# Three-block network with mixers, cross-attention and top-k mixture-of-experts layers

A Trainium2 kernel in Tile, and a series of changes to it. Each change is traced through the code, then its result is given.

The kernel keeps 256 tokens of width 1024 in SBUF and takes them through two mixer and cross-attention blocks and one second-kind block, each with a 16-expert MoE. Large tiles rotate through a few shared tags, `t8` with 9 slots, `raw` with 7 and `hl` with 6 in SBUF, and `y` and `r` with 4 each in PSUM. In each MoE the normalised tokens are split into `xsh` and `xsl`, `Dm` marks the token for every expert slot, and `gather` multiplies them into `XG` for four experts at a time; `up` then reads `XG` and the expert weights. Most expert weights arrive by DMA on the sync queue, some of them ahead through `preload`. Data dependences and slot reuse are ordered by the framework, `mmp` and `flip` keep their PE instructions in program order, and `after` adds order on one engine.

## The inputs

The reference program's inputs, by name, type and shape:

~~~text
x: float32 [1, 256, 1024]
mem: float32 [1, 256, 1024]
w_in: float32 [2, 1024, 2576]
w_a2: float32 [2, 16, 256]
b_a: float32 [2, 256]
gla_norm_g: float32 [2, 512]
w_s: float32 [2, 4, 128, 128]
b_s: float32 [2, 4, 128]
sgu_ln_g: float32 [2, 512]
sgu_ln_b: float32 [2, 512]
w_out: float32 [2, 1024, 1024]
wq_x: float32 [2, 1024, 1024]
wk_x: float32 [2, 1024, 1024]
wv_x: float32 [2, 1024, 1024]
wo_x: float32 [2, 1024, 1024]
w_router: float32 [1024, 16]
b_router: float32 [16]
w_gate: float32 [2, 16, 1024, 512]
w_up: float32 [2, 16, 1024, 512]
w_down: float32 [2, 16, 512, 1024]
ln_g: float32 [2, 3, 1024]
ln_b: float32 [2, 3, 1024]
p_2: float32 [1, 1, 256, 256]
mix_norm_g_2: float32 [1, 1024]
w_in_2: float32 [1, 1024, 6160]
conv_w_2: float32 [1, 4, 1536]
conv_b_2: float32 [1, 1536]
dt_bias_2: float32 [1, 16]
a_log_2: float32 [1, 16]
d_skip_2: float32 [1, 16]
ssd_norm_g_2: float32 [1, 1024]
w_out_a_2: float32 [1, 512, 1024]
w_out_b_2: float32 [1, 1024, 1024]
w_out_2: float32 [1, 1024, 1024]
ffn_norm_g_2: float32 [1, 1024]
w_rg_2: float32 [1, 1024, 4]
b_rg_2: float32 [1, 4]
w_re_2: float32 [1, 1024, 16]
b_re_2: float32 [1, 16]
w_gate_2: float32 [1, 16, 1024, 512]
w_up_2: float32 [1, 16, 1024, 512]
w_down_2: float32 [1, 16, 512, 1024]
w_ple_proj_2: float32 [1, 256, 1024]
w_ple_gate_2: float32 [1, 1024, 1024]
final_norm_g_2: float32 [1024]
~~~

## The kernel

This version passes the check below. Parts that the changes do not touch are left out, as marked.

~~~python
from contextlib import nullcontext
import concourse.bass as bass
import concourse.tile as tile
from concourse import mybir
F32 = mybir.dt.float32
F32R = mybir.dt.float32r
I32 = mybir.dt.int32
BF16 = mybir.dt.bfloat16
AF = mybir.ActivationFunctionType
OP = mybir.AluOpType
AX = mybir.AxisListType
PSUM = bass.MemoryType.PSUM
T = 256
D = 1024
KT = D // 128
NE = 16
CAP = 64
ALPHA = 4.0 ** 0.25
NEG = -1.0e30
class Net:
    def __init__(self, tc, aps, cap=CAP, fallback=True, layers=2, bufs=(7, 6, 9, 2), flex=(4, 5, 4), late=2,
                 hp=("ln", "xm"), ao=1, plat=6, an=((2, 4), (3, 5), 3)):
        self.hp = hp
        self.ao = ao
        self.plat = plat
        self.an = an
        self.late = late
        self.flex = flex
        self.early = {}
        self.ready = {}
        self.due = []
        self.bufs = bufs
        self.layers = layers
        self.tc, self.nc, self.a = tc, tc.nc, aps
        self.cap = cap
        self.fallback = fallback
    def t8(self, name, shape=None, dtype=F32):
        return self.sb.tile(shape or [128, 2, 1024], dtype, tag="t8", name=name, bufs=self.NT8)
    def s2(self, name, shape, dtype=F32):
        return self.sb.tile(shape, dtype, tag="s2", name=name, bufs=6)
    def sm(self, name, shape, dtype=F32, bufs=2):
        return self.sb.tile(shape, dtype, tag=name, name=name, bufs=bufs)
    def const(self, name, shape, dtype=F32):
        return self.sb.tile(shape, dtype, tag="c_" + name, name=name, bufs=1)
    def acc(self, shape, name="acc"):
        return self.ps.tile(shape, F32, tag="y", name=name, bufs=4)
    def rp(self, shape, name="rp"):
        return self.ps.tile(shape, F32, tag="r", name=name, bufs=4)
    def mm(self, out, l, r, start, stop):
        return self.nc.tensor.matmul(out, lhsT=l, rhs=r, start=start, stop=stop, skip_group_check=True)
    def pin(self, ins):
        self.tc.keep_in_program_order(ins)
        return ins
    def mmp(self, *a):
        return self.pin(self.mm(*a))
    def flip(self, out, a):
        return self.pin(self.nc.tensor.transpose(out, a, self.ident))
    def tt(self, out, a, b, op):
        return self.nc.vector.tensor_tensor(out, a, b, op=op)
    def mul(self, out, a, b):
        return self.tt(out, a, b, OP.mult)
    def add(self, out, a, b):
        self.tt(out, a, b, OP.add)
    def stt(self, out, a, s, b, op0, op1, **k):
        return self.nc.vector.scalar_tensor_tensor(out, a, s, b, op0=op0, op1=op1, **k)
    def ts(self, out, a, s1, s2, op0, op1=None):
        if op1 is None:
            return self.nc.vector.tensor_scalar(out, a, s1, None, op0=op0)
        return self.nc.vector.tensor_scalar(out, a, s1, s2, op0=op0, op1=op1)
    def act(self, out, a, f, **k):
        return self.nc.scalar.activation(out, a, f, **k)
    def cp(self, out, a):
        return self.nc.scalar.activation(out, a, AF.Copy)
    def rsqrt(self, out, v, eps, scale=1.0, near=False):
        n = v.shape[-1]
        (self.nc.vector if near else self.nc.gpsimd).tensor_scalar(out, v, scale, eps, op0=OP.mult, op1=OP.add)
        self.nc.gpsimd.tensor_tensor(out, out, self.mhalf[:, :n], op=OP.pow)
    def bcast(self, ap1, n):
        return bass.AP(tensor=ap1.tensor, offset=ap1.offset, ap=[[0, 128], [1, n]])
    def setup(self):
        nc = self.nc
        self.ident = self.const("ident", [128, 128])
        self.mhalf = self.const("mhalf", [128, 16])
        d = self.jp = self.s2("jp", [128, 128])
        nc.gpsimd.iota(d, pattern=[[1, 128]], base=0, channel_multiplier=-1,
                       allow_small_or_imprecise_dtypes=True)
        self.ts(self.ident, d, 0.0, None, OP.is_equal)
        nc.vector.memset(self.mhalf, -0.5)
    def setup1(self):
# ... lines 90 to 98 left out
        self.upb = self.const("upb", [128, 128], BF16)
        self.ts(self.upb, d, 0.0, None, OP.is_gt)
        self.oneb = self.const("oneb", [128, 128], BF16)
        nc.vector.memset(self.oneb, 1.0)
        self.ts(self.upinc, d, 0.0, None, OP.is_ge)
        self.ts(self.later, d, 0.0, 1.0 / 16.0, OP.is_lt, OP.mult)
        nc.vector.memset(self.later[64:128, 0:64], 0.0)
        nc.vector.memset(self.half, 0.0)
        nc.vector.memset(self.half[0:64, 0:1], 1.0 / 16.0)
        nc.vector.memset(self.half[64:128, 1:2], 1.0 / 16.0)
        self.side = self.const("side", [128, 2])
        self.ts(self.side, self.half, 16.0, None, OP.mult)
        self.i2 = self.const("i2", [128, 64])
        self.add(self.i2, self.ident[:, 0:64], self.ident[:, 64:128])
        nc.gpsimd.iota(self.iot, pattern=[[1, CAP]], base=1, channel_multiplier=0,
                       allow_small_or_imprecise_dtypes=True)
        if self.cap < CAP:
            nc.vector.memset(self.iot[:, self.cap:], -1.0)
        scr = self.s2("scr", [128, 128])
        self.stt(scr[:, 0:64], self.i2, 1.0, self.iot, OP.mult, OP.mult, accum_out=self.slot)
        e = self.s2("e4", [128, 4, 4])
        nc.gpsimd.iota(e, pattern=[[-1, 4], [1, 4]], base=0, channel_multiplier=0,
                       allow_small_or_imprecise_dtypes=True)
        self.ts(self.tri4, e, 0.0, -1.0e-37, OP.is_lt, OP.mult)
    def load(self, W, k0, segs, nk=4):
        n = sum(s[1] for s in segs)
        raw = self.sb.tile([128, nk, n], F32, tag="raw", name="raw", bufs=self.NRAW)
        o = 0
        for c0, w in segs:
            self.tc.keep_in_program_order(self.nc.sync.dma_start(
                raw[:, :, o:o + w], W[k0 * 128:(k0 + nk) * 128, c0:c0 + w].rearrange("(k p) f -> p k f", p=128)))
            o += w
        return raw
    def piece(self, W, k0, segs, nk=4):
        key = W.tensor.name, W.offset, k0, segs[0][0]
        if key in self.ready:
            return self.ready.pop(key)
        raw = self.early.pop(key, None)
        if raw is None:
            raw = self.load(W, k0, segs, nk)
        n = raw.shape[-1]
        gr = self.GR if n <= 512 else 1
        out = []
        for j in range(0, nk, gr):
            hl = self.sb.tile([128, 2, gr, n], F32R, tag="hl", name="whl", bufs=self.NHL)
            self.split(hl[:, 0], hl[:, 1], raw[:, j:j + gr])
            out += [(hl[:, 0, i], hl[:, 1, i]) for i in range(gr)]
        return out
    def ahead(self, split, items):
        for i, (W, k0, segs, nk) in enumerate(items):
            key = W.tensor.name, W.offset, k0, segs[0][0]
            if i < split:
                self.ready[key] = self.piece(W, k0, segs, nk)
            else:
                self.early[key] = self.load(W, k0, segs, nk)
    def preload(self, i, Wg, Wu, Wd):
        n = self.flex[i]
        self.rooms = ["t8"] * n + ["raw"] * self.NRAW + ["hl"] * self.NHL + ["vec"]
        self.loaded = 0
        todo = [(w, e, h) for p in range(2) for w in (0, 1) for h in range(2) for e in (2 * p, 2 * p + 1)]
        self.experts = {}
        for key in todo[:self.NRAW + n]:
            self.experts[key] = self.expert_load((Wg, Wu, Wd), *key)
    def expert_load(self, W, w, e, h):
        if self.loaded < len(self.rooms):
            room = self.rooms[self.loaded]
        else:
            m = (self.loaded - len(self.rooms)) % (self.NRAW + self.NHL)
            room = "raw" if m < self.NRAW else "hl"
        self.loaded += 1
        k, f = (8, 512) if w < 2 else (4, 1024)
        n = {"raw": self.NRAW, "hl": self.NHL, "t8": self.NT8, "vec": 1}[room]
        raw = self.sb.tile([128, k // 2, f], F32, tag=room, name="we", bufs=n)
        self.tc.keep_in_program_order(self.nc.sync.dma_start(
            raw, W[w][e].rearrange("(p k) f -> p k f", k=k)[:, h * (k // 2):(h + 1) * (k // 2), :]))
        return raw
    def expert(self, W, w, e, h):
        key = w, e, h
        return self.experts.pop(key) if key in self.experts else self.expert_load(W, w, e, h)
    def split(self, hi, lo, src):
        self.cp(hi, src)
        return self.tt(lo, src, hi.bitcast(F32), OP.subtract)
    def urgent(self, what):
        return self.tc.high_priority() if what in self.hp else nullcontext()
    def after(self, ins):
        return self.tc.issue_after(ins) if ins else nullcontext()
    def proj(self, x, W, segs, tok=(), feat=(), kt=KT):
        xh, xl = x
        A = {(tt, i): self.acc([128, n]) for i, (c, n) in enumerate(tok) for tt in range(2)}
        Fp = [self.acc([128, 2, T], "facc") for _ in range((len(feat) + 1) // 2)]
        nk = min(kt, 4 if sum(s[1] for s in segs) <= 512 else 2)
        for kh in range(kt // nk):
# ... lines 191 to 211 left out
    def transpose_split(self, src, kt=KT, name="xT"):
        r = self.t8(name + "h", [128, kt, T], F32R), self.t8(name + "l", [128, kt, T], F32R)
        with self.urgent("ts"):
            for c in range(kt // 4):
                for tt in range(2):
                    self.turn(r, src, tt, c)
        return r
    def vec(self, aps):
        v = self.sb.tile([128, 2, D], F32, tag="vec", name="vec", bufs=1)
        for i, a in enumerate(aps):
            n = 1
            for s in a.shape:
                n *= s
            self.nc.gpsimd.dma_start(v[:, i, :n], self.bcast(a, n))
        return v
    def layer_norm(self, x, l, i, at_once=False):
        nc = self.nc
        v = self.vec([self.a["ln_g"][l, i], self.a["ln_b"][l, i]])
        r = self.t8("xTh", [128, KT, T], F32R), self.t8("xTl", [128, KT, T], F32R)
        gb = self.cols[:, 0, i], self.cols[:, 1, i]
        tmp = {}
        def part(tt, c, A):
            with self.urgent("ln"):
                return steps(tt, c, A)
        def steps(tt, c, A):
# ... lines 237 to 239 left out
            st = tmp[tt]
            with self.after(tmp.get("first")):
                if at_once:
                    self.stt(o[c], o[c], ALPHA, A, OP.mult, OP.add, accum_out=st[:, 0, c:c + 1])
                else:
                    self.stt(o[c], o[c], ALPHA, A, OP.mult, OP.add)
                    nc.vector.bn_stats(st[:, c, :], o[c])
            if c == 0:
                return
            mv = self.sm("mv", [128, 2])
            rs = self.sm("rs", [128, 1])
            if at_once:
                self.ts(mv[:, 0:1], st[:, 0, 0:1], st[:, 0, 1:2], -1.0 / D, OP.add, OP.mult)
                tmp["first"] = self.ts(mv[:, 1:2], mv[:, 0:1], 0.03125, None, OP.mult).ins
                ss = self.sm("ss", [128, 1])
                self.act(r[1][:, :, tt * 128:(tt + 1) * 128], x[:, tt, :].rearrange("p (a b) -> p a b", a=KT), AF.Square,
                         scale=0.03125, bias=mv[:, 1:2], accum_out=ss)
                self.rsqrt(rs, ss, 1e-5)
            else:
                nc.vector.bn_aggr(mv, st)
                self.rsqrt(rs, mv[:, 1:2], 1e-5)
            for c in range(2):
                self.ts(o[c], o[c], mv[:, 0:1], rs, OP.add if at_once else OP.subtract, OP.mult)
                self.turn(r, x, tt, c, gb)
            def rest():
                self.mul(x[:, tt, :], x[:, tt, :], v[:, 0, :])
                self.add(x[:, tt, :], x[:, tt, :], v[:, 1, :])
            self.due.append(rest)
        return part, r
    def before_moe(self, x, rw, v, mean, keep, got):
        nc = self.nc
        w, G, B, n = rw
        xs = [self.t8(i, None, F32R) for i in ("xsh", "xsl")]
        lg = self.sm("lg", [128, 40], bufs=1)[:, :2 * n].rearrange("p (t n) -> p t n", t=2)
        mv, q, st, rs, nr = {}, {}, {}, {}, {}
        def views(tt):
            z = x[:, tt, :] if mean else keep[:, tt, :]
            return [z] + [z.rearrange("p (j k) -> p k j", k=KT)] + \
                [i[:, tt, :].rearrange("p (k j) -> p k j", k=KT) for i in xs]
        def normal(tt):
            z = views(tt)[0]
            if mean:
                self.act(z, x[:, tt, :], AF.Identity, scale=rs[tt], bias=nr[tt])
            else:
                self.act(z, x[:, tt, :], AF.Copy, scale=rs[tt])
        def high(tt):
            _, z, h, _ = views(tt)
            return self.cp(h, z).ins
        def low(tt):
            _, z, h, o = views(tt)
            nc.gpsimd.tensor_tensor(o, z, h.bitcast(F32), op=OP.subtract)
        def finish(tt):
            self.mul(x[:, tt, :], x[:, tt, :], v[:, 0, :])
            self.add(x[:, tt, :], x[:, tt, :], v[:, 1, :])
        def part(tt, c, A):
            with self.urgent("bm"):
                return steps(tt, c, A)
        def steps(tt, c, A):
            o = x[:, tt, c * 512:(c + 1) * 512]
            if c == 0:
                st[tt] = self.sm("st", [128, 2, 6])
                q[tt] = self.acc([128, n], "q")
            if mean:
                self.stt(o, o, ALPHA, A, OP.mult, OP.add)
            else:
# ... lines 305 to 308 left out
                kk = 4 * c + j
                nc.tensor.transpose(p[:, j, :], x[:, tt, kk * 128:(kk + 1) * 128], self.ident)
            self.cp(z, p)
            if mean:
                nc.vector.bn_stats(st[tt][:, c, :], o)
            for j in range(4):
                kk = 4 * c + j
                turned = self.mm(q[tt], z[:, j, :], w[:, kk, :], kk == 0, kk == KT - 1).ins
            if c == 0:
                if tt:
                    normal(0)
                    high(0)
                return
            rs[tt] = self.sm("rs", [128, 1])
            if mean:
                mv[tt] = self.sm("mv", [128, 2])
                nc.vector.bn_aggr(mv[tt], st[tt])
                self.rsqrt(rs[tt], mv[tt][:, 1:2], 1e-5, near=True)
            else:
                ss = self.sm("ss", [128, 1])
                self.act(xs[1][:, tt, :], x[:, tt, :], AF.Square, scale=0.03125, accum_out=ss)
                self.rsqrt(rs[tt], ss, 1e-6, near=True)
            p = q[tt]
            if mean:
                g = self.sm("lgt", [128, n])
                self.stt(g, G, mv[tt][:, 0:1], p, OP.mult, OP.add)
                p = g
                nr[tt] = self.sm("nr", [128, 1])
                self.stt(nr[tt], mv[tt][:, 0:1], -1.0, rs[tt], OP.mult, OP.mult)
            self.stt(lg[:, tt, :], p, rs[tt], B, OP.mult, OP.add)
            if tt == 0:
                return turned
            low(0)
            normal(1)
        def second(exp):
            with self.after(exp):
                h = high(1)
            low(1)
            if exp:
                with self.after(h):
                    self.warm()
        got.extend((lg, xs, second, (lambda: [finish(t) for t in range(2)]) if mean else None))
        return part
    def gain_cols(self, g, b=None):
        c = self.sm("gc", [128, 2, KT], bufs=1)
        for i, a in enumerate((g, b)):
            if a is not None:
                self.nc.gpsimd.dma_start(c[:, i, :], a.rearrange("(p k) -> p k", k=KT))
        return c[:, 0], c[:, 1] if b is not None else None
    def norm_cols(self, l):
        r = self.s2("lnr", [48, 128])
        for i, n in enumerate(("ln_g", "ln_b")):
            self.nc.gpsimd.dma_start(r[24 * i:24 * i + 24], self.a[n][l].rearrange("n (k p) -> (n k) p", p=128))
        p = self.rp([128, 48], "lnp")
        self.nc.tensor.transpose(p, r, self.ident[0:48, 0:48])
        c = self.sm("lnc", [128, 2, 3, KT], bufs=1)
        self.cp(c, p.rearrange("p (a n k) -> p a n k", a=2, n=3))
        return c
    def turn(self, r, x, tt, c, gb=None):
        p = self.rp([128, 4, 128], "trp")
        for j in range(4):
            kk = 4 * c + j
            last = self.nc.tensor.transpose(p[:, j, :], x[:, tt, kk * 128:(kk + 1) * 128], self.ident)
        o = [t[:, 4 * c:4 * c + 4, tt * 128:(tt + 1) * 128] for t in r]
        if gb:
            t = self.s2("t32", [128, 4, 128])
            for j in range(4):
                g, b = (v[:, 4 * c + j:4 * c + j + 1] for v in gb)
                if j % 2:
                    self.ts(t[:, j, :], p[:, j, :], g, b, OP.mult, OP.add)
                else:
                    self.act(t[:, j, :], p[:, j, :], AF.Identity, scale=g, bias=b)
            self.anchor = self.split(o[0], o[1], t).ins
        elif len(o) == 2:
            self.split(o[0], o[1], p)
        else:
            return last.ins, self.cp(o[0], p).ins
    def rms_norm(self, x, g, out, v=None, tts=(0, 1)):
        if v is None:
            v = self.vec([g])
        for tt in tts:
            ss = self.sm("ss", [128, 1])
            o = out[:, tt, :]
            self.act(o, x[:, tt, :], AF.Square, accum_out=ss)
            rs = self.sm("rs", [128, 1])
            self.rsqrt(rs, ss, 1e-6, 1.0 / D)
            self.stt(o, x[:, tt, :], rs, v[:, 0, :], OP.mult, OP.mult)
        return out
    def proj_full(self, x, W, done, meanwhile=None):
        A = {(tt, c): self.acc([128, 512]) for tt in range(2) for c in range(2)}
        last, early = [None] * 5, None
        for k0 in (0, 4):
            w = [self.piece(W, k0, [(c * 512, 512)]) for c in range(2)]
            if k0 and meanwhile:
                meanwhile()
            for i in range(4):
                tt, c = (i // 2, i % 2) if k0 else (i % 2, i // 2)
                for j, (hi, lo) in enumerate(w[c]):
                    kk, s = k0 + j, slice(tt * 128, (tt + 1) * 128)
                    with self.after(last[i] if kk >= KT - self.late else None):
                        self.mm(A[tt, c], x[0][:, kk, s], hi, kk == 0, False)
# ... lines 410 to 418 left out
    def flush(self):
        for f in self.due:
            with self.tc.issue_after(self.anchor):
                f()
        self.due = []
    def mixer1(self, xT, l, mid=None):
        nc, a = self.nc, self.a
        W = a["w_in"][l]
# ... lines 427 to 430 left out
        v2 = self.sb.tile([128, 4, 512], F32, tag="vec", name="v2", bufs=1)
# ... lines 432 to 472 left out
        A, _ = self.proj(xT, W, [(512, 512)], tok=[(0, 512)])
# ... lines 474 to 477 left out
        A, _ = self.proj(xT, W, [(1024, 512)], tok=[(0, 512)])
# ... lines 479 to 483 left out
        for i, c0 in enumerate((2064, 1552)):
            A, _ = self.proj(xT, W, [(c0, 512)], tok=[(0, 512)])
# ... lines 486 to 502 left out
        S = self.sb.tile([128, 2, 2, 128], F32, tag="m", name="S", bufs=1)
# ... lines 504 to 536 left out
        wsT = self.sb.tile([128, 4, 128], F32, tag="m", name="wsT", bufs=1)
# ... lines 538 to 550 left out
    def mem_load(self):
        mem = self.t8("mem")
        self.nc.gpsimd.dma_start(mem, self.a["mem"][0].rearrange("(t p) d -> p t d", p=128))
        return mem
    def mem_T(self, mem=None):
        if mem is None:
            mem = self.t8("mem")
            self.nc.sync.dma_start(mem, self.a["mem"][0].rearrange("(t p) d -> p t d", p=128))
        return self.transpose_split(mem, name="mT")
    def mem_k(self, mT, l):
        kT = self.t8("kT", [128, 8, T])
        def step(c):
            _, Fp = self.proj(mT, self.a["wk_x"][l], [(c * 512, 512)], feat=[0, 128, 256, 384])
            for i in range(2):
                self.cp(kT[:, 4 * c + 2 * i:4 * c + 2 * i + 2, :], Fp[i])
        return kT, step
    def mem_v(self, mT, l):
        v = self.t8("v")
        def step(c):
            A, _ = self.proj(mT, self.a["wv_x"][l], [(c * 512, 512)], tok=[(0, 512)])
            for tt in range(2):
                self.cp(v[:, tt, c * 512:(c + 1) * 512], A[tt, 0])
        return v, step
    def xattn(self, xT, kv, l, after, meanwhile):
        nc, a = self.nc, self.a
        kT, v = kv[:2]
# ... lines 577 to 579 left out
        def query(c):
            _, Fp = self.proj(xT, a["wq_x"][l], [(c * 512, 512)], feat=[0, 128, 256, 384])
            with self.urgent("xq"):
                for i in range(2):
                    self.cp(qT[:, 4 * c + 2 * i:4 * c + 2 * i + 2, :], Fp[i])
# ... lines 585 to 658 left out
    def rank4(self, v, g, name):
        me = v[:, :, :, None].to_broadcast([128, g, 4, 4])
        ot = v[:, :, None, :].to_broadcast([128, g, 4, 4])
        d, c = self.s2("rkd", [128, g, 4, 4]), self.s2("rkc", [128, g, 4, 4], BF16)
        self.tt(d, ot, me, OP.subtract)
        self.tt(c, d, self.tri4[:, None, :, :].to_broadcast([128, g, 4, 4]), OP.is_gt)
        r = self.sm(name, [128, g, 4], bufs=1)
        self.nc.vector.tensor_reduce(r, c, axis=AX.X, op=OP.add)
        return r
    def best(self, v, e):
        g, n = v.shape[1:]
        m = self.sm("bmx", [128, 16])[:, :g]
        self.nc.vector.tensor_reduce(m, v, axis=AX.X, op=OP.max)
        self.tt(e, v, m[:, :, None].to_broadcast([128, g, n]), OP.subtract)
        return self.act(e, e, AF.Exp).ins
    def warm(self):
        self.act(self.sm("warm", [128, 1], bufs=1), self.mhalf[:, 0:1], AF.Silu)
    def route1(self, lg):
        e = self.sm("re", [128, 40], bufs=1)[:, :32].rearrange("p (t n) -> p t n", t=2)
        exp = self.best(lg, e)
        e8 = e.rearrange("p t (g e) -> p (t g) e", e=4)
        rk = self.rank4(lg.rearrange("p t (g e) -> p (t g) e", e=4), 8, "rk")
        m = self.sm("m8", [128, 8, 4], bufs=1)
        self.stt(m, rk, 2.0, e8, OP.is_lt, OP.mult)
# ... lines 683 to 685 left out
        gs = self.sm("gsel", [128, 2, 4])
        self.ts(gs, gr, 0.0, None, OP.is_equal)
        g8 = gs.rearrange("p t g -> p (t g)")[:, :, None].to_broadcast([128, 8, 4])
        sel = self.sm("sel", [128, 2, 16], BF16)
        self.stt(sel.rearrange("p t (g e) -> p (t g) e", e=4), rk, 2.0, g8, OP.is_lt, OP.mult)
        def weights():
            gate = self.sm("gate", [128, 2, 16], bufs=1)
            self.mul(gate, sel, e)
            den = self.sm("den", [128, 2])
            self.nc.vector.tensor_reduce(den, gate, axis=AX.X, op=OP.add)
            self.nc.vector.reciprocal(den, den)
            self.mul(gate, gate, den[:, :, None].to_broadcast([128, 2, 16]))
            return gate
        return sel, weights, exp
    def route2(self, lg):
        v = lg.rearrange("p t (g e) -> p (t g) e", e=4)
        rk = self.rank4(v, 10, "rk2").rearrange("p (t g) e -> p t g e", t=2)
        gs = self.sm("gsel", [128, 2, 4])
        self.ts(gs, rk[:, :, 0, :], 0.0, None, OP.is_equal)
        sel = self.sm("sel", [128, 2, 16], BF16)
        for tt in range(2):
            self.stt(sel[:, tt, :].rearrange("p (g e) -> p g e", e=4), rk[:, tt, 1:5, :], 2.0,
                     gs[:, tt, :, None].to_broadcast([128, 4, 4]), OP.is_lt, OP.mult)
        def weights():
            e = self.sm("re", [128, 40], bufs=1).rearrange("p (t n) -> p t n", t=2)
            with self.after(self.best(v, e.rearrange("p t (g e) -> p (t g) e", e=4))):
                self.warm()
            pw = self.sm("pw", [128, 2])
            self.nc.vector.tensor_reduce(pw, e[:, :, 0:4], axis=AX.X, op=OP.add)
            gate = self.sm("gate", [128, 2, 16], bufs=1)
            self.mul(gate, sel, e[:, :, 4:20])
            den = self.sm("den", [128, 2])
            self.nc.vector.tensor_reduce(den, gate, axis=AX.X, op=OP.add)
            self.mul(den, den, pw)
            self.nc.vector.reciprocal(den, den)
            self.mul(gate, gate, den[:, :, None].to_broadcast([128, 2, 16]))
            return gate
        return sel, weights, None
    def moe(self, lg, xs, second, finish, gc, route, Wg, Wu, Wd, fill, source):
        nc = self.nc
        gain, offset = gc
        W = Wg, Wu, Wd
        with self.urgent("rt"):
            sel, weights, exp = route(lg)
        second(exp)
        pp = self.rp([128, 2, 16], "pp")
        self.mm(pp[:, 0, :], self.upb, sel[:, 0, :], True, True)
        self.mm(pp[:, 1, :], self.oneb, sel[:, 0, :], True, False)
        self.mm(pp[:, 1, :], self.upb, sel[:, 1, :], False, True)
        pos = self.sm("pos", [128, 2, 16], bufs=1)
        self.stt(pos, pp, 1.0, sel, OP.add, OP.mult)
        Dm = self.t8("Dm", [128, 2, 16, 64], F32R)
        def slots(e, n, tts=slice(0, 2)):
            m = tts.stop - tts.start
            return self.tt(Dm[:, tts, e:e + n, :], self.iot[:, None, None, :].to_broadcast([128, m, n, 64]),
                    pos[:, tts, e:e + n, None].to_broadcast([128, m, n, 64]), OP.is_equal)
        XG = {}
        def gather(e, ks):
            if e >= NE:
                return
            if e not in XG:
                XG[e] = self.t8("XG", [128, KT, 4, 64])
            with self.urgent("ga"):
                ps = {k: self.rp([128, 2, 4, 64], "gath") for k in ks}
                for i in range(2):
                    for k, p in ps.items():
                        for kk in (k, k + 1):
                            for tt in range(2):
                                self.mmp(p[:, kk - k], xs[i][:, tt, kk * 128:(kk + 1) * 128], Dm[:, tt, e:e + 4, :],
                                         tt == 0 and i == 0 and kk == k, tt == 1 and i == 1)
                for k, p in ps.items():
                    for kk in (k, k + 1):
                        o, g = XG[e][:, kk], gain[:, kk:kk + 1]
                        if offset is None:
                            if kk % 2:
                                self.ts(o, p[:, kk - k], g, None, OP.mult)
                            else:
                                self.act(o, p[:, kk - k], AF.Copy, scale=g)
                        elif kk % 2:
                            self.ts(o, p[:, kk - k], g, offset[:, kk:kk + 1], OP.mult, OP.add)
                        else:
                            self.act(o, p[:, kk - k], AF.Identity, scale=g, bias=offset[:, kk:kk + 1])
        slots(0, 4, slice(0, 1))
        slots(0, 4, slice(1, 2))
        gather(0, (0, 2, 4, 6))
        for e in (4, 8, 12):
            last = slots(e, 4)
        gate = weights()
        if finish:
            with self.after(last.ins):
                finish()
        over = None
        if self.fallback:
            pp = self.rp([128, 16], "cnt")
            for tt in range(2):
                self.mm(pp, self.oneb, sel[:, tt, :], tt == 0, tt == 1)
            cm = self.sm("cm", [128, 1])
            nc.vector.tensor_reduce(cm, pp, axis=AX.X, op=OP.max)
            flag = self.sm("flag", [128, 1], I32)
            go = self.sm("go", [128, 2, 16], bufs=1)
            self.stt(go, pos, float(self.cap), gate, OP.is_gt, OP.mult)
            over = (flag, go)
        fill("head")
        gsl = self.sm("gsl", [128, 8])
        Y = {(tt, c): self.acc([128, 512], "ysum") for tt in range(2) for c in range(2)}
# ... lines 791 to 803 left out
        def up(i, w):
            p = self.rp([128, 512], "gu")
            g = XG[i // 2 * 4]
            for h in range(2):
                ws = [self.expert(W, w, 2 * i + s, h) for s in range(2)]
                for j in range(4):
                    kk = 4 * h + j
                    for s in range(2):
                        self.mmp(p[64 * s:64 * s + 64], g[:, kk, 2 * (i % 2) + s, :], ws[s][:, j, :],
                                 kk == 0, kk == KT - 1)
            return p
        H, DT, PS = {}, {}, {}
        def middle(pg, pu):
            t = self.t8("mid", [128, 3, 512])
            sg, h = t[:, 0], t[:, 1].rearrange("p (j q) -> p j q", j=4)
            self.act(sg, pg, AF.Silu)
            self.mul(h.rearrange("p j q -> p q j"), sg.rearrange("p (q j) -> p q j", j=4),
                     pu.rearrange("p (q j) -> p q j", j=4))
            return h, t[:, 2].rearrange("p (j q) -> p j q", j=4)
        def turned(i, h):
            pt = self.rp([128, 4, 128], "gut")
            for j in range(4):
                self.flip(pt[:, j, :], h[0][:, j, :])
            H[i] = h[1]
            self.cp(H[i], pt)
# ... lines 829 to 858 left out
        def spread(i):
            for c, parts in enumerate(PS.pop(i)):
                for tt in range(2):
                    for j, d in enumerate(parts):
                        self.mmp(Y[tt, c], DT[i][:, tt * 128:(tt + 1) * 128], d, i == 0 and j == 0,
                                 i == NE // 2 - 1 and j == 1)
# ... lines 865 to 889 left out
    def overflow(self, over, Y, source, Wg, Wu, Wd):
# ... lines 891 to 895 left out
        with tc.If(rv > 0):
# ... lines 897 to 907 left out
            with tc.For_i(0, NE) as e:
# ... lines 909 to 911 left out
                for i, W in enumerate((Wg, Wu)):
                    A = [self.rp([128, 512], "facc") for _ in range(2)]
# ... lines 914 to 939 left out
    def setup2(self):
# ... lines 941 to 956 left out
        self.dist = dist = self.sb.tile([128, 384], F32, tag="m", name="dist", bufs=1)
# ... lines 958 to 964 left out
    def attention(self, qk, v):
# ... lines 966 to 982 left out
        def mix(h, e):
            with self.urgent("am"):
                pt = self.rp([128, 3, 128], "apt")
                for i in range(3):
                    nc.tensor.transpose(pt[:, i, :], e[:, i * 128:(i + 1) * 128], self.ident)
                pT = self.s2("apT", [128, 3, 128])
                self.cp(pT, pt)
                self.mm(po[0][:, h, :], pT[:, 0, :], v[:, 0, h * 64:(h + 1) * 64], True, True)
                self.mm(po[1][:, h, :], pT[:, 1, :], v[:, 0, h * 64:(h + 1) * 64], True, False)
                self.mm(po[1][:, h, :], pT[:, 2, :], v[:, 1, h * 64:(h + 1) * 64], False, True)
        e = [scores(0), scores(1)]
        def steps(hs):
            if not po:
                po.extend(self.acc([128, 8, 64], "po") for _ in range(2))
            for h in hs:
                mix(h, e.pop(0))
                if h < 6:
                    e.append(scores(h + 2))
        def finish():
            with self.urgent("af"):
                nc.vector.reciprocal(sm, sm)
                o = self.t8("ao", [128, 2, 512])
                for tt in range(2):
                    self.mul(o[:, tt, :].rearrange("p (h d) -> p h d", h=8), po[tt],
                             sm[:, tt, :, None].to_broadcast([128, 8, 64]))
            return self.transpose_split(o, kt=4, name="oT")
        return steps, finish
    def ssd(self, xs, bc, zs, dt):
# ... lines 1011 to 1031 left out
        Y = []
# ... lines 1033 to 1074 left out
    def mixer2(self, x, hT, after, meanwhile):
        nc, a = self.nc, self.a
        W = a["w_in_2"][0]
        A, _ = self.proj(hT, W, [(1024, 512)], tok=[(0, 512)])
# ... lines 1079 to 1127 left out
        A, _ = self.proj(hT, W, [(1536, 512), (4096, 16)], tok=[(0, 512), (512, 16)])
# ... lines 1129 to 1144 left out
        A, _ = self.proj(hT, W, [(2048, 512)], tok=[(0, 512)])
# ... lines 1146 to 1149 left out
        def gates(g, c0, c):
            A, _ = self.proj(hT, W, [(c0 + c * 512, 512)], tok=[(0, 512)])
            for tt in range(2):
                self.act(g[:, tt, c * 512:(c + 1) * 512], A[tt, 0], AF.Tanh, scale=half[tt])
# ... lines 1154 to 1160 left out
        for c in range(2):
            A, _ = self.proj(oT, a["w_out_a_2"][0], [(c * 512, 512)], tok=[(0, 512)], kt=4)
# ... lines 1163 to 1166 left out
        for c in range(2):
            A, _ = self.proj(uT, a["w_out_b_2"][0], [(c * 512, 512)], tok=[(0, 512)])
# ... lines 1169 to 1174 left out
    def ple_load(self):
        o = self.t8("ple")
        self.nc.gpsimd.dma_start(o[:, 0, 0:512].rearrange("p (t d) -> p t d", t=2),
                                 self.a["p_2"][0, 0].rearrange("(t p) d -> p t d", p=128))
        return o
    def ple_turn(self, o):
        pt = o[:, 0, 0:512].rearrange("p (t d) -> p t d", t=2)
        t = self.t8("pT", [128, 2, 2, T], F32R)
        hi, lo = t[:, 0], t[:, 1]
        p = self.rp([128, 2, T], "ptp")
        for j in range(2):
            for tt in range(2):
                self.nc.tensor.transpose(p[:, j, tt * 128:(tt + 1) * 128], pt[:, tt, j * 128:(j + 1) * 128], self.ident)
        self.split(hi, lo, p)
        return hi, lo
    def ple_proj(self, hi, lo, o):
        for c in range(2):
            w = self.piece(self.a["w_ple_proj_2"][0], 0, [(c * 512, 512)], 2)
            ps = [self.rp([128, 512], "plp") for _ in range(2)]
            for tt, p in enumerate(ps):
                for kk, (h, l) in enumerate(w):
                    s = slice(tt * 128, (tt + 1) * 128)
                    self.mm(p, hi[:, kk, s], h, kk == 0, False)
                    self.mm(p, hi[:, kk, s], l, False, False)
                    self.mm(p, lo[:, kk, s], h, False, kk == 1)
            for tt, p in enumerate(ps):
                self.cp(o[:, tt, c * 512:(c + 1) * 512], p)
# ... lines 1202 to 1211 left out
        def part(tt, c, A):
            g = self.s2("pg8", [128, 512])
            s = slice(c * 512, (c + 1) * 512)
            self.act(g, A, AF.Sigmoid)
            self.mul(ple[:, tt, s], ple[:, tt, s], g)
            self.add(ple[:, tt, s], ple[:, tt, s], x[:, tt, s])
            if c:
                self.rms_norm(ple, None, out, v, (tt,))
        self.proj_full(xT, a["w_ple_gate_2"][0], part)
        return out
    def run(self, out, upto=None):
        tc = self.tc
        self.NRAW, self.NHL, self.NT8, self.GR = self.bufs
        with tc.tile_pool(name="sb", bufs=1) as self.sb, \
                tc.tile_pool(name="ps", bufs=1, space=PSUM) as self.ps:
            r = self.body(upto)
            o = out[0].rearrange("(t p) d -> p t d", p=128)
            for tt in range(2):
                self.nc.sync.dma_start(o[:, tt, :], r[:, tt, :])
    def body(self, upto):
# ... lines 1232 to 1239 left out
        for l in range(self.layers):
            def mid():
                nonlocal mT
                mT = self.mem_T()
# ... lines 1244 to 1268 left out
            rw = self.fold(rw1, self.cols[:, 0, 1], self.cols[:, 1, 1])
            v_ = self.vec([a["ln_g"][l, 1], a["ln_b"][l, 1]])
            gc = self.gain_cols(a["ln_g"][l, 1], a["ln_b"][l, 1])
            got = []
            def after():
                return self.before_moe(x, rw, v_, True, None, got)
            self.xattn(xT0, (k, v), l, after, lambda: self.preload(l, a["w_gate"][l], a["w_up"][l], a["w_down"][l]))
            if upto == ("x2", l):
                return x
            def fill(where):
                nonlocal k, v, vs
                if where == "next":
                    if l + 1 < self.layers:
                        W, V = a["w_in"][l + 1], a["wv_x"][1]
                        items = [(V, 0, [(0, 512)], 4), (V, 4, [(0, 512)], 4)]
                        self.ahead(self.an[0][0], (items + [(W, k0, [(0, 512), (1536, 16)], 2) for k0 in (0, 2, 4, 6)])[:self.an[0][1]])
                    else:
                        W = a["w_in_2"][0]
                        self.ahead(self.an[1][0], [(W, k0, [(c0, 512)], 4) for c0 in (1024, 0, 512) for k0 in (0, 4)][:self.an[1][1]])
                if l:
                    return
                if where == "head":
                    k = k1
                if where == 6:
                    self.mem1 = self.mem_load()
                if where == 7:
                    self.mT1 = self.mem_T(self.mem1)
                if where == "tail":
                    v, vs = self.mem_v(self.mT1, 1)
                    vs(0)
            Y = self.moe(*got, gc, self.route1, a["w_gate"][l], a["w_up"][l], a["w_down"][l], fill, x)
            fill("tail")
            part, xT = self.layer_norm(x, l, 2, l + self.ao > 1)
            for tt in range(2):
                for c in range(2):
                    part(tt, c, Y[tt, c])
            if upto == ("x3", l):
                self.flush()
                return x
        got = []
        def after():
            rw = self.router_weights([(a["w_rg_2"][0], a["b_rg_2"][0]), (a["w_re_2"][0], a["b_re_2"][0])])
            rw = self.fold(rw, self.cw[:, 60:68])
            v = None
            self.gc = self.gain_cols(a["ffn_norm_g_2"][0])
            return self.before_moe(x, rw, v, False, self.t8("h2"), got)
        self.mixer2(x, xT, after, lambda: self.preload(2, a["w_gate_2"][0], a["w_up_2"][0], a["w_down_2"][0]))
        if upto == "m2":
            return x
        def hidden():
            return self.rms_norm(x, a["ffn_norm_g_2"][0], self.t8("h2"))
        ple = None
        def fill(where):
            nonlocal ple
            if where == "head":
                ple = self.ple_load()
            if where == 0:
                ple = self.ple_turn(ple) + (ple,)
            if where == self.plat:
                self.ple_proj(*ple)
            if where == "next":
                self.ahead(self.an[2], [(a["w_ple_gate_2"][0], k0, [(c0, 512)], 4) for k0 in (0, 4) for c0 in (0, 512)])
        Y = self.moe(*got, self.gc, self.route2, a["w_gate_2"][0], a["w_up_2"][0], a["w_down_2"][0], fill, hidden)
        return self.tail(x, Y, ple[2])
_INS = ['x', 'mem', 'w_in', 'w_a2', 'b_a', 'gla_norm_g', 'w_s', 'b_s', 'sgu_ln_g', 'sgu_ln_b', 'w_out',
        'wq_x', 'wk_x', 'wv_x', 'wo_x', 'w_router', 'b_router', 'w_gate', 'w_up', 'w_down', 'ln_g', 'ln_b',
        'p_2', 'mix_norm_g_2', 'w_in_2', 'conv_w_2', 'conv_b_2', 'dt_bias_2', 'a_log_2', 'd_skip_2',
        'ssd_norm_g_2', 'w_out_a_2', 'w_out_b_2', 'w_out_2', 'ffn_norm_g_2', 'w_rg_2', 'b_rg_2', 'w_re_2',
        'b_re_2', 'w_gate_2', 'w_up_2', 'w_down_2', 'w_ple_proj_2', 'w_ple_gate_2', 'final_norm_g_2']
def kernel(**inputs):
# ... lines 1339 to 1343 left out
    nc = _bacc.Bacc("TRN2", target_bir_lowering=False, num_devices=1, dynamic_dma_scratch_size=8192)
    arrays, aps = {}, {}
    for name in _INS:
        a = _np.ascontiguousarray(inputs[name])
        arrays[f"in_{name}_dram"] = a
        aps[name] = nc.dram_tensor(f"in_{name}_dram", a.shape, _mybir.dt.from_np(a.dtype),
                                   kind="ExternalInput").ap()
    out = nc.dram_tensor("out_0_dram", (1, T, D), F32, kind="ExternalOutput").ap()
    with _tile.TileContext(nc, schedule_with_timeline_sim=True) as tc:
        Net(tc, aps).run(out)
    r = _run(nc, [arrays], core_ids=[0])
    return r.results[0]["out_0_dram"]
~~~

## The check

Each version is built for the chip and then run in the instruction-level simulator with its race detector on. The run must end, and the outputs must be finite and agree with the reference within bounds. A version can fail by a data race (a PSUM bank conflict among them), a semaphore race, a deadlock, NaN or inf, wrong values, a read of memory that it has not written, or a refusal by the build. The simulator fills memory that was never written with NaN and refuses most reads of bytes that still belong to an earlier tile. Tile gives a tile its slot at its first write; tiles of one tag take their slots in the order in which the code first writes them, while other ready work may be reordered; a deadlock over slots is found when the kernel is built.

## Change 1, to the kernel above

This one passes the check and is taken as given; some later changes start from it.

~~~diff
--- before.py
+++ after.py
@@ -18,8 +18,8 @@
 ALPHA = 4.0 ** 0.25
 NEG = -1.0e30
 class Net:
-    def __init__(self, tc, aps, cap=CAP, fallback=True, layers=2, bufs=(7, 6, 9, 2), flex=(4, 5, 4), late=2,
-                 hp=("ln", "xm"), ao=1, plat=6, an=((2, 4), (3, 5), 3)):
+    def __init__(self, tc, aps, cap=CAP, fallback=True, layers=2, bufs=(7, 6, 9, 2), flex=(1, 2, 2), late=2,
+                 hp=("ln", "xm"), ao=1, plat=7, an=((0, 4), (0, 5), 0)):
         self.hp = hp
         self.ao = ao
         self.plat = plat
@@ -152,19 +152,18 @@
             else:
                 self.early[key] = self.load(W, k0, segs, nk)
     def preload(self, i, Wg, Wu, Wd):
-        n = self.flex[i]
-        self.rooms = ["t8"] * n + ["raw"] * self.NRAW + ["hl"] * self.NHL + ["vec"]
+        r, t = self.NRAW, self.flex[i]
+        self.rooms = ["raw"] * 2 + ["t8"] + ["raw"] * 4 + ["t8"] + ["raw"] * (r - 6) + ["hl"] * self.NHL + ["t8"] * (1 + t)
+        self.round = ["raw"] * 3 + ["vec"] + ["raw"] * (r - 3) + ["hl"] * self.NHL + ["t8"] * t
         self.loaded = 0
         todo = [(w, e, h) for p in range(2) for w in (0, 1) for h in range(2) for e in (2 * p, 2 * p + 1)]
+        todo += [(2, e, h) for h in range(2) for e in range(2)]
         self.experts = {}
-        for key in todo[:self.NRAW + n]:
+        for key in todo[:len(self.rooms)]:
             self.experts[key] = self.expert_load((Wg, Wu, Wd), *key)
     def expert_load(self, W, w, e, h):
-        if self.loaded < len(self.rooms):
-            room = self.rooms[self.loaded]
-        else:
-            m = (self.loaded - len(self.rooms)) % (self.NRAW + self.NHL)
-            room = "raw" if m < self.NRAW else "hl"
+        i = self.loaded
+        room = self.rooms[i] if i < len(self.rooms) else self.round[(i - len(self.rooms)) % len(self.round)]
         self.loaded += 1
         k, f = (8, 512) if w < 2 else (4, 1024)
         n = {"raw": self.NRAW, "hl": self.NHL, "t8": self.NT8, "vec": 1}[room]
@@ -254,10 +253,10 @@
                 ss = self.sm("ss", [128, 1])
                 self.act(r[1][:, :, tt * 128:(tt + 1) * 128], x[:, tt, :].rearrange("p (a b) -> p a b", a=KT), AF.Square,
                          scale=0.03125, bias=mv[:, 1:2], accum_out=ss)
-                self.rsqrt(rs, ss, 1e-5)
+                self.rsqrt(rs, ss, 1e-5, near=True)
             else:
                 nc.vector.bn_aggr(mv, st)
-                self.rsqrt(rs, mv[:, 1:2], 1e-5)
+                self.rsqrt(rs, mv[:, 1:2], 1e-5, near=True)
             for c in range(2):
                 self.ts(o[c], o[c], mv[:, 0:1], rs, OP.add if at_once else OP.subtract, OP.mult)
                 self.turn(r, x, tt, c, gb)
@@ -318,6 +317,7 @@
                 if tt:
                     normal(0)
                     high(0)
+                    low(0)
                 return
             rs[tt] = self.sm("rs", [128, 1])
             if mean:
@@ -338,16 +338,14 @@
             self.stt(lg[:, tt, :], p, rs[tt], B, OP.mult, OP.add)
             if tt == 0:
                 return turned
-            low(0)
             normal(1)
         def second(exp):
             with self.after(exp):
                 h = high(1)
-            low(1)
             if exp:
                 with self.after(h):
                     self.warm()
-        got.extend((lg, xs, second, (lambda: [finish(t) for t in range(2)]) if mean else None))
+        got.extend((lg, xs, (second, lambda: low(1)), (lambda: [finish(t) for t in range(2)]) if mean else None))
         return part
     def gain_cols(self, g, b=None):
         c = self.sm("gc", [128, 2, KT], bufs=1)
@@ -727,7 +725,7 @@
         W = Wg, Wu, Wd
         with self.urgent("rt"):
             sel, weights, exp = route(lg)
-        second(exp)
+        second[0](exp)
         pp = self.rp([128, 2, 16], "pp")
         self.mm(pp[:, 0, :], self.upb, sel[:, 0, :], True, True)
         self.mm(pp[:, 1, :], self.oneb, sel[:, 0, :], True, False)
@@ -756,20 +754,21 @@
                 for k, p in ps.items():
                     for kk in (k, k + 1):
                         o, g = XG[e][:, kk], gain[:, kk:kk + 1]
-                        if offset is None:
-                            if kk % 2:
-                                self.ts(o, p[:, kk - k], g, None, OP.mult)
-                            else:
-                                self.act(o, p[:, kk - k], AF.Copy, scale=g)
-                        elif kk % 2:
-                            self.ts(o, p[:, kk - k], g, offset[:, kk:kk + 1], OP.mult, OP.add)
+                        b = None if offset is None else offset[:, kk:kk + 1]
+                        if kk % 2:
+                            last = self.ts(o, p[:, kk - k], g, b, OP.mult, None if b is None else OP.add)
                         else:
-                            self.act(o, p[:, kk - k], AF.Identity, scale=g, bias=offset[:, kk:kk + 1])
+                            self.act(o, p[:, kk - k], AF.Copy if b is None else AF.Identity, scale=g,
+                                     **({} if b is None else {"bias": b}))
+            return last
         slots(0, 4, slice(0, 1))
-        slots(0, 4, slice(1, 2))
-        gather(0, (0, 2, 4, 6))
-        for e in (4, 8, 12):
-            last = slots(e, 4)
+        first = slots(0, 4, slice(1, 2)).ins
+        with self.after(first):
+            second[1]()
+        last = gather(0, (0, 2, 4, 6))
+        with self.after(first):
+            for e in (4, 8, 12):
+                slots(e, 4)
         gate = weights()
         if finish:
             with self.after(last.ins):
@@ -1320,9 +1319,9 @@
         ple = None
         def fill(where):
             nonlocal ple
-            if where == "head":
+            if where == 5:
                 ple = self.ple_load()
-            if where == 0:
+            if where == 6:
                 ple = self.ple_turn(ple) + (ple,)
             if where == self.plat:
                 self.ple_proj(*ple)
~~~

## Change 2, on top of change 1

~~~diff
--- before.py
+++ after.py
@@ -18,7 +18,7 @@
 ALPHA = 4.0 ** 0.25
 NEG = -1.0e30
 class Net:
-    def __init__(self, tc, aps, cap=CAP, fallback=True, layers=2, bufs=(7, 6, 9, 2), flex=(1, 2, 2), late=2,
+    def __init__(self, tc, aps, cap=CAP, fallback=True, layers=2, bufs=(7, 6, 9, 2), flex=(1, 3, 1), late=2,
                  hp=("ln", "xm"), ao=1, plat=7, an=((0, 4), (0, 5), 0)):
         self.hp = hp
         self.ao = ao
@@ -286,7 +286,7 @@
             return self.cp(h, z).ins
         def low(tt):
             _, z, h, o = views(tt)
-            nc.gpsimd.tensor_tensor(o, z, h.bitcast(F32), op=OP.subtract)
+            self.tt(o, z, h.bitcast(F32), OP.subtract)
         def finish(tt):
             self.mul(x[:, tt, :], x[:, tt, :], v[:, 0, :])
             self.add(x[:, tt, :], x[:, tt, :], v[:, 1, :])
@@ -342,6 +342,7 @@
         def second(exp):
             with self.after(exp):
                 h = high(1)
+            low(1)
             if exp:
                 with self.after(h):
                     self.warm()
~~~

The change sets `flex` to (1, 3, 1), moves the subtraction in `low` from gpsimd to the vector engine, and adds a `low(1)` call in `second` beside the later one. Two things are to be checked: whether `Dm` and `XG[0]` can get `t8` slots beside the experts preloaded for `l == 1`, and whether both writes of `xsl` read final `z` and `h` before `finish` alters `x`.

With 3 in `flex` for `l == 1`, `rooms` has 19 entries, 2 + 1 + 3 = 6 of them `"t8"`, and `todo` with its 20 keys fills them all. `xsh` and `xsl` bring the tag to eight tiles and `Dm` to nine, which is `NT8`. The next tile of the tag is `XG[0]`, first written by the `self.act` for `kk` = 0 in `gather`.

None of the nine can leave before it. Three of the experts are gate or up pieces, and `up` multiplies those with `g = XG[i // 2 * 4]`. Three are down pieces, whose input `H[i]` comes out of `up`. `Dm`, `xsh` and `xsl` are read again by the gathers for experts 4, 8 and 12, which need tag `r`; its four slots hold the `gath` tiles, and these empty only into `XG[0]`. `XG[0]` waits for tiles that wait for `XG[0]`, so the build stops.

Both `low(1)` calls follow `normal(1)` and `high(1)` in the code and precede `finish`, so they store the same values and add no fault.

Verdict: it deadlocks.

Result: the version deadlocked.

~~~text
DeadlockException: Deadlock detected!
Tile gc_8537 (needed by I-8538, InstDMACopy from kernel.py::355) is waiting for a slot of tag 'gc' (without tag= or offset=, a tile's tag is its name) of pool 'sb' (bufs=1); all of that tag's slots are held by gc_4623.
Tile we_5492 (needed by I-5493, InstDMACopy from kernel.py::171) is waiting for a slot of tag 'raw' of pool 'sb' (bufs=7); all of that tag's slots are held by we_5068, we_5070, we_5074, we_5076, we_5078, we_5080, we_5084.
Tile XG_5273 (needed by I-5310, InstActivation from kernel.py::71) is waiting for a slot of tag 't8' of pool 'sb' (bufs=9); all of that tag's slots are held by Dm_5269, we_5072, we_5082, we_5098, we_5100, we_5102, we_5104, xsh_4981, xsl_4982.
[cut]
~~~

## Change 3, on top of change 1

~~~diff
--- before.py
+++ after.py
@@ -18,7 +18,7 @@
 ALPHA = 4.0 ** 0.25
 NEG = -1.0e30
 class Net:
-    def __init__(self, tc, aps, cap=CAP, fallback=True, layers=2, bufs=(7, 6, 9, 2), flex=(1, 2, 2), late=2,
+    def __init__(self, tc, aps, cap=CAP, fallback=True, layers=2, bufs=(7, 6, 9, 2), flex=(1, 3, 1), late=2,
                  hp=("ln", "xm"), ao=1, plat=7, an=((0, 4), (0, 5), 0)):
         self.hp = hp
         self.ao = ao
@@ -286,7 +286,7 @@
             return self.cp(h, z).ins
         def low(tt):
             _, z, h, o = views(tt)
-            nc.gpsimd.tensor_tensor(o, z, h.bitcast(F32), op=OP.subtract)
+            self.tt(o, z, h.bitcast(F32), OP.subtract)
         def finish(tt):
             self.mul(x[:, tt, :], x[:, tt, :], v[:, 0, :])
             self.add(x[:, tt, :], x[:, tt, :], v[:, 1, :])
~~~

The change sets `flex` to (1, 3, 1) and moves the subtraction in `low` from gpsimd to the vector engine. Two things are to be checked: whether `XG[0]` can get a `t8` slot while the experts preloaded for `l == 1`, `xsh`, `xsl` and `Dm` hold theirs, and whether `low(1)`, now bound by `self.after(first)`, completes `xsl` before `gather` reads it.

`t` in `preload` is 3 for `l == 1`, so `rooms` names `"t8"` at places 2, 7 and 15 to 18. The slice `todo[:len(self.rooms)]` takes 19 keys, and six experts sit in `t8`: `(0, 0, 1)`, `(1, 1, 1)`, `(1, 3, 1)` and three down pieces with `w` = 2. Then `xsh`, `xsl` and `Dm` are written. That is 6 + 3 = 9 of 9 slots, and `XG[0]` asks for a tenth at its first `self.act`.

The gate and up pieces are freed by matmuls in `up`, which read `XG[0]` for pair 0 and for pair 1. The down pieces need `H[0]`, made from the results of `up`. `xsh`, `xsl` and `Dm` serve three more gathers, and those need PSUM tag `r`, whose four slots hold `gath` tiles waiting to be copied into `XG[0]`. Every holder waits for the tile that waits for them, and the build ends there.

`low(1)` on the vector engine is queued behind `first`, which needs `pos`, `iot` and the slot of `Dm` and nothing from `low(1)`. The matmuls wait on its write, so this place holds.

Verdict: it deadlocks.

Result: the version deadlocked.

~~~text
DeadlockException: Deadlock detected!
Tile gc_8535 (needed by I-8536, InstDMACopy from kernel.py::354) is waiting for a slot of tag 'gc' (without tag= or offset=, a tile's tag is its name) of pool 'sb' (bufs=1); all of that tag's slots are held by gc_4622.
Tile we_5490 (needed by I-5491, InstDMACopy from kernel.py::171) is waiting for a slot of tag 'raw' of pool 'sb' (bufs=7); all of that tag's slots are held by we_5067, we_5069, we_5073, we_5075, we_5077, we_5079, we_5083.
Tile XG_5271 (needed by I-5308, InstActivation from kernel.py::71) is waiting for a slot of tag 't8' of pool 'sb' (bufs=9); all of that tag's slots are held by Dm_5267, we_5071, we_5081, we_5097, we_5099, we_5101, we_5103, xsh_4980, xsl_4981.
[cut]
~~~

## Change 4, on top of change 1

~~~diff
--- before.py
+++ after.py
@@ -18,7 +18,7 @@
 ALPHA = 4.0 ** 0.25
 NEG = -1.0e30
 class Net:
-    def __init__(self, tc, aps, cap=CAP, fallback=True, layers=2, bufs=(7, 6, 9, 2), flex=(1, 2, 2), late=2,
+    def __init__(self, tc, aps, cap=CAP, fallback=True, layers=2, bufs=(7, 6, 9, 2), flex=(2, 2, 1), late=2,
                  hp=("ln", "xm"), ao=1, plat=7, an=((0, 4), (0, 5), 0)):
         self.hp = hp
         self.ao = ao
@@ -286,7 +286,7 @@
             return self.cp(h, z).ins
         def low(tt):
             _, z, h, o = views(tt)
-            nc.gpsimd.tensor_tensor(o, z, h.bitcast(F32), op=OP.subtract)
+            self.tt(o, z, h.bitcast(F32), OP.subtract)
         def finish(tt):
             self.mul(x[:, tt, :], x[:, tt, :], v[:, 0, :])
             self.add(x[:, tt, :], x[:, tt, :], v[:, 1, :])
~~~

The change sets `flex` to (2, 2, 1) and moves the subtraction in `low` from gpsimd to the vector engine. Two things are to be checked: whether `Dm` and `XG[0]` can get `t8` slots for `l == 0` beside the preloaded experts, `xsh`, `xsl` and the kept `k1`, and whether `low(1)`, now bound by `self.after(first)`, completes `xsl` before `gather` reads it.

For `l == 0`, `flex` now gives 2, so `rooms` has 18 entries with 2 + (1 + 2) = 5 of `"t8"`, all filled by `preload`. This MoE also carries `k1`: `fill("head")` does `k = k1`, and `xattn` of layer 1 reads it, so its slot stays taken throughout. With `xsh` and `xsl` the tag holds 5 + 1 + 2 = 8 tiles. `Dm` takes the ninth, and `XG[0]`, first written by the `self.act` for `kk` = 0, finds none.

`k1` goes only in the next layer. The five experts are three gate or up pieces, read in `up` together with `XG[0]`, and two down pieces, which need `H[0]` from that same `up`. `Dm`, `xsh` and `xsl` wait for the gathers of experts 4, 8 and 12; these need tag `r`, and its four slots are full of `gath` tiles that drain into `XG[0]`. The circle closes on `XG[0]` in the first MoE, while the kernel is built.

`low(1)` follows `first` on the vector engine, `first` does not depend on it, and the matmuls wait for `xsl`. This place holds.

Verdict: it deadlocks.

Result: the version deadlocked.

~~~text
DeadlockException: Deadlock detected!
Tile gc_4622 (needed by I-4623, InstDMACopy from kernel.py::354) is waiting for a slot of tag 'gc' (without tag= or offset=, a tile's tag is its name) of pool 'sb' (bufs=1); all of that tag's slots are held by gc_1628.
Tile we_2494 (needed by I-2495, InstDMACopy from kernel.py::171) is waiting for a slot of tag 'raw' of pool 'sb' (bufs=7); all of that tag's slots are held by we_2073, we_2075, we_2079, we_2081, we_2083, we_2085, we_2089.
Tile XG_2275 (needed by I-2312, InstActivation from kernel.py::71) is waiting for a slot of tag 't8' of pool 'sb' (bufs=9); all of that tag's slots are held by Dm_2271, kT_1057, we_2077, we_2087, we_2103, we_2105, we_2107, xsh_1986, xsl_1987.
[cut]
~~~

## Change 5, on top of change 1

This one passes the check and is taken as given; a later change starts from it.

~~~diff
--- before.py
+++ after.py
@@ -18,8 +18,8 @@
 ALPHA = 4.0 ** 0.25
 NEG = -1.0e30
 class Net:
-    def __init__(self, tc, aps, cap=CAP, fallback=True, layers=2, bufs=(7, 6, 9, 2), flex=(1, 2, 2), late=2,
-                 hp=("ln", "xm"), ao=1, plat=7, an=((0, 4), (0, 5), 0)):
+    def __init__(self, tc, aps, cap=CAP, fallback=True, layers=2, bufs=(7, 6, 9, 2), flex=(1, 2, 1), late=2,
+                 hp=("ln", "xm"), ao=1, plat=6, an=((0, 4), (0, 5), 0)):
         self.hp = hp
         self.ao = ao
         self.plat = plat
@@ -157,9 +157,8 @@
         self.round = ["raw"] * 3 + ["vec"] + ["raw"] * (r - 3) + ["hl"] * self.NHL + ["t8"] * t
         self.loaded = 0
         todo = [(w, e, h) for p in range(2) for w in (0, 1) for h in range(2) for e in (2 * p, 2 * p + 1)]
-        todo += [(2, e, h) for h in range(2) for e in range(2)]
         self.experts = {}
-        for key in todo[:len(self.rooms)]:
+        for key in todo[:r + 2]:
             self.experts[key] = self.expert_load((Wg, Wu, Wd), *key)
     def expert_load(self, W, w, e, h):
         i = self.loaded
@@ -286,7 +285,7 @@
             return self.cp(h, z).ins
         def low(tt):
             _, z, h, o = views(tt)
-            nc.gpsimd.tensor_tensor(o, z, h.bitcast(F32), op=OP.subtract)
+            self.tt(o, z, h.bitcast(F32), OP.subtract)
         def finish(tt):
             self.mul(x[:, tt, :], x[:, tt, :], v[:, 0, :])
             self.add(x[:, tt, :], x[:, tt, :], v[:, 1, :])
~~~

## Change 6, on top of change 1

~~~diff
--- before.py
+++ after.py
@@ -152,18 +152,19 @@
             else:
                 self.early[key] = self.load(W, k0, segs, nk)
     def preload(self, i, Wg, Wu, Wd):
-        r, t = self.NRAW, self.flex[i]
-        self.rooms = ["raw"] * 2 + ["t8"] + ["raw"] * 4 + ["t8"] + ["raw"] * (r - 6) + ["hl"] * self.NHL + ["t8"] * (1 + t)
-        self.round = ["raw"] * 3 + ["vec"] + ["raw"] * (r - 3) + ["hl"] * self.NHL + ["t8"] * t
+        n = self.flex[i]
+        self.rooms = ["t8"] * n + ["raw"] * self.NRAW + ["hl"] * self.NHL + ["vec"]
         self.loaded = 0
         todo = [(w, e, h) for p in range(2) for w in (0, 1) for h in range(2) for e in (2 * p, 2 * p + 1)]
-        todo += [(2, e, h) for h in range(2) for e in range(2)]
         self.experts = {}
-        for key in todo[:len(self.rooms)]:
+        for key in todo[:self.NRAW + n]:
             self.experts[key] = self.expert_load((Wg, Wu, Wd), *key)
     def expert_load(self, W, w, e, h):
-        i = self.loaded
-        room = self.rooms[i] if i < len(self.rooms) else self.round[(i - len(self.rooms)) % len(self.round)]
+        if self.loaded < len(self.rooms):
+            room = self.rooms[self.loaded]
+        else:
+            m = (self.loaded - len(self.rooms)) % (self.NRAW + self.NHL)
+            room = "raw" if m < self.NRAW else "hl"
         self.loaded += 1
         k, f = (8, 512) if w < 2 else (4, 1024)
         n = {"raw": self.NRAW, "hl": self.NHL, "t8": self.NT8, "vec": 1}[room]
@@ -286,7 +287,7 @@
             return self.cp(h, z).ins
         def low(tt):
             _, z, h, o = views(tt)
-            nc.gpsimd.tensor_tensor(o, z, h.bitcast(F32), op=OP.subtract)
+            self.tt(o, z, h.bitcast(F32), OP.subtract)
         def finish(tt):
             self.mul(x[:, tt, :], x[:, tt, :], v[:, 0, :])
             self.add(x[:, tt, :], x[:, tt, :], v[:, 1, :])
~~~

The change restores the earlier `preload` and `expert_load` room order while keeping `flex` at (1, 2, 2), and moves the subtraction in `low` to the vector engine. Two things are to be checked: whether each `raw`, `hl` and `vec` expert load waits only on tiles whose release needs no later load, and whether `low(1)`, bound by `self.after(first)`, completes `xsl` before `gather` reads it.

`rooms` is n entries `"t8"`, 7 `"raw"`, 6 `"hl"` and one `"vec"`, and `preload` fills 7 + n of them: 8 pieces, all of pair 0, or 9 with `(0, 2, 0)`. Later loads take `hl`, `vec`, then turns of 7 `raw` and 6 `hl`. `up` calls `expert` in front of the `mmp` matmuls that read the piece, and those keep program order, so a slot reused from a gate or up piece waits for matmuls already in front. The down pieces are requested in lines left out; the original kernel, which passes, uses the same turns with more experts in `t8`. The first `hl` loads wait for weight splits that projections before the MoE read. In the first two MoEs the `vec` load waits for `v_`, last read in `finish`, which stands behind `gather(0, ...)` and needs no expert. In `t8` at most two experts stand beside `xsh`, `xsl`, `Dm` and `XG`.

`low(1)` follows `normal(1)` and `high(1)` and is queued behind `first`, which needs only `pos`, `iot` and the slot of `Dm`. Its two SBUF inputs start at partition 0, the same quadrant, which the Trainium skill's "VectorE: DVE Perf Modes" asks for. The `gather` matmuls come later in the code and wait on its write, and `low(0)` ran in `steps(1, 0)`.

Verdict: it passes the check.

Result: the version passed the check.

## Change 7, on top of change 5

~~~diff
--- before.py
+++ after.py
@@ -19,7 +19,7 @@
 NEG = -1.0e30
 class Net:
     def __init__(self, tc, aps, cap=CAP, fallback=True, layers=2, bufs=(7, 6, 9, 2), flex=(1, 2, 1), late=2,
-                 hp=("ln", "xm"), ao=1, plat=6, an=((0, 4), (0, 5), 0)):
+                 hp=("ln", "xm"), ao=1, plat=7, an=((0, 4), (0, 5), 0)):
         self.hp = hp
         self.ao = ao
         self.plat = plat
~~~

The change sets `plat` to 7, so `ple_proj` runs one step after `ple_turn` instead of in the same `fill` call. Two things are to be checked: whether the `raw` and `hl` tiles that `piece` takes in `ple_proj` at step 7 get slots among the remaining expert loads, and whether holding `pT` from step 6 to step 7 leaves `t8` slots for the tiles written between.

`piece` in `ple_proj` takes one `raw` tile of `nk` = 2 and, with `GR` = 2, one `hl` tile for each of two `c`. The nine preloaded keys belong to pairs 0 and 1 and are popped long before step 7; `up` requests every later gate and up piece in front of its matmuls; the down pieces are requested in lines left out, which the change does not touch. `ahead` with split 0 takes its four `raw` tiles for `w_ple_gate_2` in `fill("next")`, behind `ple_proj` in the code, so they hold no slot that `ple_proj` needs. Each `raw` tile of `ple_proj` is freed by its own `split`, and each `hl` tile by matmuls of the same call. These loads wait on nothing that comes after them.

For `t8`, layer 0 of the passing version it starts from sets the measure: `flex` is 1 there as in the third MoE, so `rooms`, `round` and the rest of `moe` match. Layer 0 carries `k1` throughout and `mem` from step 6 to step 7, two extra tiles. The third MoE now carries `ple` and `pT` over the same stretch, also two. At step 7 layer 0 adds the two tiles of `mem_T` on top, while `ple_proj` takes no `t8` tile and frees `pT`. The nine slots suffice.

Verdict: it passes the check.

Result: the version passed the check.
